# A change to a kernel

A Trainium2 kernel in Tile. Each change is traced through the code before it is run; then its result is given, and at the end why.

## The inputs

From the reference program:

~~~python
D_MODEL = 1024
BATCH = 1
SEQ = 1024
DEPTH = 2
GRID_W = 64
CTX_LEN = 256
HEAD = 64
D_RWKV = D_MODEL // 2
H_RWKV = D_RWKV // HEAD
D_CONV = D_MODEL // 4
D_FOUR = D_MODEL - D_RWKV - D_CONV
FOUR_GROUP = 64
G_FOUR = D_FOUR // FOUR_GROUP
LORA_W = 64
LORA_A = 64
LORA_G = 128
D_RWKV_IN = 3 * D_RWKV + 2 * LORA_W + 2 * LORA_A + LORA_G
RWKV_SPLITS = (D_RWKV, 2 * D_RWKV, 3 * D_RWKV, 3 * D_RWKV + LORA_W, 3 * D_RWKV + 2 * LORA_W,
               3 * D_RWKV + 2 * LORA_W + LORA_A, 3 * D_RWKV + 2 * LORA_W + 2 * LORA_A)
D_IN = D_RWKV_IN + 3 * D_CONV + D_FOUR
CONV_W = 3
N_GROUPS = 4
EXPERTS_PER_GROUP = 8
N_EXPERTS = N_GROUPS * EXPERTS_PER_GROUP
TOP_K = 2
D_EXPERT = D_MODEL // 2
MOE_BLOCK = 128
RMS_EPS = 1e-6
GN_EPS = 64e-5
kernel_name = "hybrid_rwkv7_shortconv_fourier_hmoe_dit"
_drawn_inputs = setup_inputs
def setup_inputs(seed: int = 0) -> dict:
    key = jax.random.key(seed)
    k = jax.random.split(key, 32)
    f32 = jnp.float32
    L, D = DEPTH, D_MODEL
    def nrm(i, shape, s):
        return jax.random.normal(k[i], shape, f32) * s
    return {
        "x": nrm(0, (BATCH, SEQ, D), 1.0),
        "c": nrm(1, (BATCH, D), 1.0),
        "ctx": nrm(2, (BATCH, CTX_LEN, D), 1.0),
        "c_ctx": nrm(3, (D,), 1.0),
        "ada_w": nrm(4, (L, D, 6 * D), 0.5 * D ** -0.5),
        "ada_b": nrm(5, (L, 6 * D), 0.02),
        "norm1_g": 1.0 + nrm(6, (L, D), 0.05),
        "norm2_g": 1.0 + nrm(7, (L, D), 0.05),
        "w_in": nrm(8, (L, D, D_IN), D ** -0.5),
        "mu_shift": jax.random.uniform(k[9], (L, D_RWKV_IN), f32),
        "decay_w0": jax.random.uniform(k[10], (L, 2, D_RWKV), f32, -6.0, -1.0),
        "decay_w2": nrm(11, (L, 2, LORA_W, D_RWKV), 0.5 * LORA_W ** -0.5),
        "iclr_a0": nrm(12, (L, 2, D_RWKV), 0.1),
        "iclr_a2": nrm(13, (L, 2, LORA_A, D_RWKV), 0.5 * LORA_A ** -0.5),
        "gate_g2": nrm(14, (L, LORA_G, D_RWKV), LORA_G ** -0.5),
        "k_k": 0.85 + nrm(15, (L, D_RWKV), 0.05),
        "k_a": 1.0 + nrm(16, (L, D_RWKV), 0.05),
        "r_k": nrm(17, (L, H_RWKV, HEAD), 0.1),
        "gn_w": 1.0 + nrm(18, (L, D_RWKV), 0.05),
        "gn_b": nrm(19, (L, D_RWKV), 0.02),
        "conv_w": nrm(20, (L, CONV_W, D_CONV), 0.5),
        "conv_gain": 1.0 + nrm(21, (L, D_CONV), 0.05),
        "four_gain": 1.0 + nrm(22, (L, D_FOUR), 0.05),
        "w_out": nrm(23, (L, D, D), D ** -0.5),
        "router_g_w": nrm(24, (L, D, N_GROUPS), D ** -0.5),
        "router_g_b": nrm(25, (L, N_GROUPS), 0.01),
        "router_e_w": nrm(26, (L, D, N_EXPERTS), D ** -0.5),
        "router_e_b": nrm(27, (L, N_EXPERTS), 0.01),
        "exp_gate": nrm(28, (L, N_EXPERTS, D, D_EXPERT), D ** -0.5),
        "exp_up": nrm(29, (L, N_EXPERTS, D, D_EXPERT), D ** -0.5),
        "exp_down": nrm(30, (L, N_EXPERTS, D_EXPERT, D), D_EXPERT ** -0.5),
        "final_g": 1.0 + nrm(31, (D,), 0.05),
    }
def setup_inputs(seed=0):
    import zlib
    import numpy as np
    out = dict(_drawn_inputs(seed))
    spreads = {}
    factors = {'decay_w2': 4.782,
     'iclr_a0': 5.141,
     'k_a': 2.698,
     'gn_w': 4.719,
     'gn_b': 7.865,
     'conv_gain': 3.537,
     'four_gain': 3.595,
     'router_g_b': 20.278,
     'router_e_b': 21.201,
     'norm2_g': 2.686}
    for name, (base, spread) in spreads.items():
        noise = np.random.default_rng([zlib.crc32(name.encode()), seed]).standard_normal(out[name].shape)
        drawn = base * np.exp(spread * noise) if base else spread * noise
        out[name] = __import__('jax').numpy.asarray(drawn.astype(out[name].dtype))
    for name, factor in factors.items():
        out[name] = (out[name] * factor).astype(out[name].dtype)
    return out
~~~

## The kernel

This version passes the check below. Parts that the changes do not touch are left out, as marked.

~~~python
import math
import numpy as np
from contextlib import nullcontext
import concourse.bass as bass
import concourse.tile as tile
import concourse.bacc as bacc
from concourse import mybir
F32 = mybir.dt.float32
F32R = mybir.dt.float32r
I32 = mybir.dt.int32
U32 = mybir.dt.uint32
AF = mybir.ActivationFunctionType
OP = mybir.AluOpType
AX = mybir.AxisListType
PSUM = bass.MemoryType.PSUM
DRAM = bass.MemoryType.DRAM
P = 128
D = 1024
L = 1024
LC = 256
T = L + LC
NT = T // P
KD = D // P
DEPTH = 2
# ... lines 25 to 28 left out
C = 64
NCH = T // C
CC = math.exp(-0.5)
EPS = 1e-6
# ... lines 33 to 40 stand in the diff
Q = 32 * C + 32
U_ = 2 * Q
VOFF = {}
_o = 0
for _n, _w in (("g1", 8), ("mu", 15), ("w0", 8), ("a0", 8), ("kk", 4), ("ka", 4), ("rk", 4), ("gnw", 4),
               ("gnb", 4), ("cw", 6), ("cg", 2), ("fg", 2), ("g2", 8), ("ab", 48)):
    VOFF[_n] = (_o, _w)
# ... lines 48 to 63 stand in the diff
        for ins, w in points:
            self.left += w * n / total
            first = True
            while self.cost is not None and self.left > self.cost / 2:
                self.left -= self.cost
                self.one(self.tc.issue_after(ins) if first else nullcontext())
                first = False
    def free(self, n=1e9, until=None):
        while self.cost is not None and n > 0 and not (until and until()):
            n -= self.cost
            self.one(nullcontext())
class K:
    def __init__(self, tc, a):
        self.tc, self.nc, self.a = tc, tc.nc, a
# ... lines 78 to 81 left out
        return self.sp.tile(shape, dt, name="ld", bufs=NL)
    def hl(self, shape, dt):
        return self.sp.tile(shape, dt, name="hl", bufs=NH)
    def wk(self, shape, dt):
        return self.sb.tile(shape, dt, name="wk", bufs=NW)
    def st(self, shape, dt):
        return self.sc.tile(shape, dt, name="st", bufs=NS)
    def xg(self):
        return self.sb.tile([P, D], F32, name="xg", bufs=3)
    def split(self, hi, lo, src, eng=None):
        nc = self.nc
        nc.scalar.activation(hi, src, AF.Copy)
        (eng or nc.vector).tensor_tensor(lo, src, hi.bitcast(F32), op=OP.subtract)
    def consts(self, pool):
        nc, a = self.nc, self.a
        self.ident = pool.tile([P, P], F32, name="ident")
# ... lines 98 to 105 left out
        self.hsel2 = pool.tile([P, 2], F32, name="hsel2")
# ... lines 107 to 126 left out
    def ada(self, cols, wt, bt, ps, dst=None):
        nc, a = self.nc, self.a
        st = {}
# ... lines 130 to 141 left out
        def work(k, ws):
            if k == 0:
                st["ps"] = ps()
            for q, p in enumerate(part):
                nc.tensor.matmul(st["ps"][p, :], self.cc[:, k, :], ws[q // 2][:, q % 2 * 512:q % 2 * 512 + 512],
                                 start=(k == 0), stop=(k == KD - 1))
            if k < KD - 1:
                return
            b = st["b"]
            for q, (p, (l, cs)) in enumerate(zip(part, half)):
                nc.vector.tensor_tensor(b[p, :], st["ps"][p, :], b[p, :], op=OP.add)
                if dst is None:
                    nc.sync.dma_start(self.mod[l][:, cs], b[p, :])
                    continue
                pt = ps()
                for j in range(4):
                    nc.tensor.matmul(pt[:, 2 * j:2 * j + 2], b[p, j * P:(j + 1) * P], self.ident[p, p], start=True,
                                     stop=True)
                nc.vector.tensor_copy(dst[:, 4 * q:4 * q + 4].rearrange("p q s -> p (q s)"), pt[:, :8])
        return [(lambda k=k: loads(k), lambda ws, k=k: work(k, ws)) for k in range(KD)]
    def norm_tile(self, xt, sp, n=D):
        nc = self.nc
        sq = sp.tile([P, n], F32, name="nrm_sq")
        ss = sp.tile([P, 1], F32, name="nrm_ss")
        nc.scalar.activation(sq, xt, AF.Square, accum_out=ss)
        sd = sp.tile([P, 1], F32, name="nrm_sd")
        nc.scalar.activation(sd, ss, AF.Sqrt, bias=self.eps[:, 0:1], scale=1.0 / n)
# ... lines 169 to 171 left out
    def begin(self, l):
        tc, nc = self.tc, self.nc
        self.hp = tc.alloc_tile_pool(name="hp", bufs=1, reuse_waits="tile")
        self.hh = self.hp.tile([P, KD, T], F32R, name="hh")
        self.hl_ = self.hp.tile([P, KD, T], F32R, name="hl")
        self.n1 = tc.alloc_tile_pool(name="n1", bufs=2, reuse_waits="tile")
        self.n1p = tc.alloc_tile_pool(name="n1p", bufs=2, space=PSUM, reuse_waits="tile")
        self.am = self.n1.tile([P, 8, 2], F32, name="am", bufs=1)
        self.vt = self.vts[l]
# ... lines 181 to 185 left out
        hp = self.hp
        wr = hp.tile([P, KD, P], F32, name="wr")
        self.nc.sync.dma_start(wr, self.a["w_in"][l, j])
        wh = hp.tile([P, KD, P], F32R, name="wh", bufs=2)
# ... lines 190 to 197 left out
    def norm1(self, t0, xs):
        nc = self.nc
        n, w = len(xs), 1 if t0 < 2 else 0
        for k in range(KD):
# ... lines 202 to 204 left out
            hf = self.n1.tile([P, 512], F32, name="hf", bufs=3)
            if k % 2:
                nc.scalar.activation(hf[:, :n * P], ps[:, :n * P], AF.Identity, bias=self.mc[:, k, w:w + 1],
                                     scale=self.am[:, k, w:w + 1])
# ... lines 209 to 211 left out
            sl = slice(t0 * P, (t0 + n) * P)
            self.split(self.hh[:, k, sl], self.hl_[:, k, sl], hf[:, :n * P], nc.gpsimd if k % 4 == 3 else None)
    def start(self, x):
        nc, tc = self.nc, self.tc
        self.begin(0)
        wp = tc.alloc_tile_pool(name="ad", bufs=2, side="right", reuse_waits="tile")
        pp = tc.alloc_tile_pool(name="adp", bufs=1, space=PSUM, reuse_waits="tile")
        w_a = lambda: wp.tile([P, 1024], F32, name="w", bufs=6)
        p_a = lambda: pp.tile([P, 512], F32, name="ps", bufs=2)
        b_a = lambda: wp.tile([P, 512], F32, name="b", bufs=2)
        mc = self.ada([(0, 0), (0, D)], w_a, b_a, p_a, self.mc)
        xs = []
        for t in range(NT):
            xt = wp.tile([P, D], F32, name="xt", bufs=NT)
            nc.sync.dma_start(xt, x[t * P:(t + 1) * P, :])
            r = self.norm_tile(xt, wp)
            nc.vector.tensor_scalar(xt, xt, r, None, op0=OP.mult)
            xs.append(xt)
            for loads, work in mc[t:t + 1]:
                work(loads())
        self.scales()
        for j in (12, 13):
            self.pre[j] = self.weights(0, j)
        for t0, n in ((0, 2), (2, 4), (6, 4)):
            self.norm1(t0, xs[t0:t0 + n])
        for cols in ([(0, 2 * D), (0, 3 * D)], [(0, 4 * D)]):
            for loads, work in self.ada(cols, w_a, b_a, p_a):
                work(loads())
        for p in (pp, wp):
            p.release()
        self.begun()
    def inproj(self, l, last):
        nc, tc, a = self.nc, self.tc, self.a
        t0_, ns = (2, 1) if last else (0, 2)
        tl = slice(t0_ * P, T)
        hh, hl = self.hh, self.hl_
# ... lines 248 to 254 stand in the diff
        nc.vector.tensor_scalar(oka, self.vec("ka", 0, 4), -1.0, 1.0, op0=OP.mult, op1=OP.add)
        wah = sp.tile([P, 2, 8], F32, name="wah")
        nc.vector.tensor_scalar(wah[:, 0], self.vec("w0", 0, 8), 0.5, None, op0=OP.mult)
        nc.vector.tensor_scalar(wah[:, 1], self.vec("a0", 0, 8), 0.5, None, op0=OP.mult)
        rst = un.tile([P, HT], F32, name="rst")
        nc.vector.memset(rst, 1.0)
        nc.vector.memset(rst.rearrange("q (u t) -> q u t", t=C)[:, :, 0:1], 0.0)
        msk = un.tile([P, 2, 2, P], F32, name="msk")
        nc.sync.dma_start(msk, a["amask"])
        w2 = un.tile([P, 512], F32, name="w2")
        a2 = un.tile([P, 512], F32, name="a2")
        nc.sync.dma_start(w2, a["decay_w2"][l])
        nc.sync.dma_start(a2, a["iclr_a2"][l])
        zs = sp.tile([P, T], F32, name="zs")
        nc.gpsimd.memset(zs, 0.0)
# ... lines 270 to 296 stand in the diff
            nc.sync.dma_start(sl[1:P:4, :, :-1], zl[1:P:4, :, 1:])
            nc.sync.dma_start(zs[2:P:4, LC + 64:], z[2:P:4, LC:T - 64])
            nc.sync.dma_start(zs[3:P:4, LC:T - 64], z[3:P:4, LC + 64:])
            if ctx:
# ... lines 301 to 304 left out
            ts = slice(0, T) if ctx else slice(LC, T)
            nc.scalar.activation(z[:, ts], z[:, ts], AF.Copy, scale=om[:, j:j + 1])
            nc.vector.scalar_tensor_tensor(z[:, ts], zs[:, ts], self.vec("mu", j), z[:, ts], op0=OP.mult, op1=OP.add)
            return z
# ... lines 309 to 323 stand in the diff
                n = 5
                ps = bank()
                for t in range(n):
                    for e in range(2):
                        nc.tensor.matmul(ps[64 * e:64 * e + 64, t * P:(t + 1) * P],
                                         inv[:, t0 + t, e:e + 1].to_broadcast([P, 64]), self.ident,
                                         start=True, stop=True)
                sl = slice(t0 * P, (t0 + n) * P)
                nc.vector.scalar_tensor_tensor(kk[:, sl], k[:, sl], self.vec("kk", p), ps[:, :n * P], op0=OP.mult,
                                               op1=OP.mult)
            return kk
        cv = lambda t, hf: t[:, hf * HT:(hf + 1) * HT].rearrange("q (c t) -> q c t", t=C)
        flat = lambda v: v.rearrange("q c t -> q (c t)")
        def gates(p, hf, d, lw, la):
            t0 = hf * HT
            hs = slice(64 * d, 64 * d + 64)
            sg = un.tile([P, HC, C], F32, name="sg")
            aa = un.tile([P, HC, C], F32, name="aa")
            for i, (w, src, dst) in enumerate(((w2, lw, sg), (a2, la, aa))):
                ps = bank().rearrange("q (h t) -> q h t", h=2)[:, :, :320]
# ... lines 344 to 350 stand in the diff
            rev = slice(None, None, -1) if d else slice(None)
            nc.vector.tensor_tensor_scan(flat(sg)[:, rev], rst, flat(sg)[:, rev], 0.0, op0=OP.mult, op1=OP.add)
            E = un.tile([P, HC, C], F32, name="E")
            Ei = un.tile([P, HC, C], F32, name="Ei")
            nc.scalar.activation(E, sg, AF.Exp, scale=-CC)
            nc.scalar.activation(Ei, sg, AF.Exp, scale=CC)
            return aa, E, Ei
        def factors(p, hf, d, r, k, kk, g, kds):
            aa, E, Ei = g
            rev = slice(None, None, -1) if d else slice(None)
            e0 = 0 if d else C - 1
            nc.vector.tensor_copy(self.wc[d][:, p, hf * HC:(hf + 1) * HC], E[:, :, e0])
            kd = un.tile([P, HC, C], F32, name="kd", bufs=2)
# ... lines 364 to 370 left out
            lo, hi = slice(0, 64), slice(64, 128)
# ... lines 372 to 382 left out
            if d == 1:
                nc.gpsimd.tensor_tensor(kds[0], kds[0], kds[1], op=OP.add)
                nc.gpsimd.tensor_tensor(kds[0], kds[0], cv(r, hf), op=OP.mult)
                nc.sync.dma_start(self.prD[p][:, hf * HT:(hf + 1) * HT], flat(kds[0]))
            return ar, bk
        def attn(p, hf, d, ar, bk):
            GR = ((0, 5), (5, 5))
            half = lambda e: slice(64 * e, 64 * e + 64)
            img = slice(hf * HC, (hf + 1) * HC)
            for e in range(2):
                h, o = half(e), half(1 - e)
                X = un.tile([P, 2, HC, C], F32, name="X", bufs=2)
                for c0, n in GR:
                    ps = bank()
                    pv = ps.rearrange("q (c s t) -> q c s t", s=2, t=C)[:, :n]
# ... lines 398 to 404 stand in the diff
                sn = "q s (n c) t -> q (s n) (c t)"
                for v, rows in ((ar[h], h), (X[o], o)):
                    nc.sync.dma_start(self.rlD[d][e][img, rows, p, :].rearrange("m q x -> q m x"),
                                      v.rearrange(sn, c=2))
                nc.sync.dma_start(self.abD[d][hf * 5:hf * 5 + 5, h, 1, p, :].rearrange("n q x -> q n x"),
                                  X[h, 1].rearrange("q (n c) t -> q n (c t)", c=2))
                m = (((p * 2 + hf) * 2 + d) * 2 + e) * HC
                nc.sync.dma_start(self.mats(self.gD, m, HC), X[h, 0])
            for c0, n in GR:
                ps = bank()
# ... lines 415 to 421 stand in the diff
                nc.sync.dma_start(self.btD[d][ch, :, p, :].rearrange("c q x -> q c x"), bt[:, :n])
        def inverse(u0, n, eng, tags=("gt", "tmp", "zt")):
            j0, n = u0 * 4 * HC, n * 4 * HC
            gt = un.tile([P, 32, 32], F32, name=tags[0])[:n]
            nc.sync.dma_start(gt, self.diag(self.gD, j0, n))
            nc.gpsimd.memset(gt.rearrange("q s t -> q (s t)")[:, 0:1024:33], 1.0)
            for j in range(30, 0, -1):
                w = 31 - j
                tmp = un.tile([P, 256], F32, name=tags[1])[:n]
# ... lines 431 to 433 left out
                eng.tensor_tensor(gt[:, 0:j, j + 1:32], gt[:, 0:j, j + 1:32], tv, op=OP.add)
            xt = un.tile([P, 32, 32], F32, name=tags[2])[:n]
# ... lines 436 to 444 stand in the diff
            lo, hi = slice(0, 32), slice(32, 64)
            for e, (r, o) in enumerate(ro):
# ... lines 447 to 486 stand in the diff
                nc.vector.scalar_tensor_tensor(y[:, s0 + 1:s0 + n], z[:, s0:s0 + n - 1], self.vec("cw", i),
# ... lines 488 to 494 stand in the diff
            for y in ys:
                z = sp.tile([P, T], F32, name="r", bufs=2)
                nc.scalar.activation(z[:, tl], y[:, tl], AF.Square)
                sq.append(z)
            ps = bank()
            for t in range(t0_, NT):
                for i in range(2):
                    nc.tensor.matmul(ps[:, t:t + 1], sq[i][:, t * P:(t + 1) * P], self.ones[:, 0:1], start=(i == 0),
                                     stop=(i == 1))
            inv = sp.tile([P, NT, 2], F32, name="inv", bufs=2).rearrange("q t e -> q (t e)")[:, t0_:NT]
            nc.scalar.activation(inv, ps[:, t0_:NT], AF.Sqrt, bias=self.eps[:, 0:1], scale=1.0 / 256)
            nc.vector.reciprocal(inv, inv)
            for c0 in range(t0_, NT, 5):
                n = min(5, NT - c0)
                ps = bank()
                for t in range(n):
                    nc.tensor.matmul(ps[:, t * P:(t + 1) * P], inv[:, c0 - t0_ + t:c0 - t0_ + t + 1].to_broadcast([P, P]),
                                     self.ident, start=True, stop=True)
                sl = slice(c0 * P, (c0 + n) * P)
                for i in range(2):
                    nc.vector.scalar_tensor_tensor(ys[i][:, sl], ys[i][:, sl], self.vec("cg", i), ps[:, :n * P],
                                                   op0=OP.mult, op1=OP.mult)
# ... lines 517 to 524 stand in the diff
                h = n // 2
                fw, bw = f[:, s0 + 1:s0 + h], f[:, s0 + n - 1:s0 + h:-1]
                nc.vector.tensor_tensor(pe[:, o + 1:o + h], fw, bw, op=OP.add)
# ... lines 528 to 531 left out
            nt = 4 if last else 5
            xc = sp.tile([P, 5, 2, P], F32, name="v")
            for t0 in range(0, nt, 4):
                ps = bank()
                n = min(4, nt - t0)
                for t in range(n):
                    for q, src in enumerate((pe, po)):
                        nc.tensor.matmul(ps[:, (2 * t + q) * P:(2 * t + q + 1) * P], src[:, (t0 + t) * P:(t0 + t + 1) * P],
                                         cs_[0][:, q * P:(q + 1) * P], start=True, stop=True)
                nc.scalar.activation(xc[:, t0:t0 + n].rearrange("q t s c -> q (t s c)"), ps[:, :256 * n], AF.Copy)
# ... lines 542 to 547 left out
            nc.scalar.activation(xe[:, :ns].rearrange("q s c -> q (s c)"), ps[0:1, :P * ns], AF.Copy)
            nc.scalar.dma_start(self.xeD[:, :ns, i * P:(i + 1) * P], xe[:, :ns])
        def gate():
            zo = yield from shifted(14, "v", 1, not last)
# ... lines 552 to 571 stand in the diff
                ys.append((yield from conv(i)))
            conv_norm(ys)
            cs_.append(sp.tile([P, T], F32, name="zs"))
            nc.sync.dma_start(cs_[0][:, :256], a["dft_ch"])
# ... lines 576 to 588 stand in the diff
            if hf == 0 and d == 0:
                kk = heads(p, rks[p][1], invs[p])
# ... lines 591 to 618 stand in the diff
        xcs, st = [], {}
        def first():
# ... lines 621 to 625 left out
            st["xe"] = xe = sp.tile([1, 2, 256], F32, name="xe", bufs=1)
            nc.sync.dma_start(xe[:, :ns], self.xeD[:, :ns])
            st["alt"] = sp.tile([P, 2], F32, name="alt", bufs=1)
            nc.sync.dma_start(st["alt"], a["alt_c"])
            st["altr"] = sp.tile([1, 2, P], F32, name="altr", bufs=1)
            nc.sync.dma_start(st["altr"], a["alt_r"])
        def finish(ps_u, v, m, n=2):
# ... lines 633 to 639 left out
            sq = sp.tile([P, 256], F32, name="RH", bufs=2)
# ... lines 641 to 649 left out
        def middle(_):
# ... lines 651 to 662 left out
            st["mid"] = mid = sp.tile([P, 2, 2], F32, name="mid", bufs=1)
            for i in range(2):
                nc.vector.tensor_scalar(mid[:, :ns, i], ps[:, :ns, i], self.vec("fg", i), None, op0=OP.mult)
        SEGS = ((LC, L, (0, 1, 2, 3), "dft_l"), (0, LC, (4,), "dft_c"))
# ... lines 667 to 671 left out
        def rows(s, lt, dt):
            s0, N, tiles, _ = SEGS[s]
# ... lines 674 to 687 left out
            last = lt == n - 1
# ... lines 689 to 695 left out
            if last:
                nc.vector.tensor_copy(fz[:, 1, :, 0], mid[:, s])
            t0 = s0 + lt * P
            nc.sync.dma_start(self.oT[6:8, :, t0:t0 + P].rearrange("i q t -> q i t"), fz[:, 0, :, :P])
            f = 0 if last else 1
# ... lines 701 to 704 left out
    def fill(self, work):
        ready = []
        for i in range(len(work)):
# ... lines 708 to 713 stand in the diff
    @staticmethod
    def diag(t, b, n):
        return bass.AP(tensor=t.tensor, offset=t.offset + b * Q, ap=[[Q, n], [C, 32], [1, 32]])
    def scan(self, l, last):
        nc, a = self.nc, self.a
        sp, pp = self.sc, self.scp
# ... lines 720 to 724 left out
        def half(e):
            return slice(64 * e, 64 * e + 64)
        def load(d, n):
# ... lines 728 to 730 left out
            for e in range(2):
                RL = ld([P, 2, 4, 2, C], F32)
# ... lines 733 to 736 left out
            AB = ld([P, 2, 4, 2, C], F32)
            nc.sync.dma_start(AB.rearrange("q s p c t -> q (s p c t)"), self.abD[d][hg].rearrange("q s p x -> q (s p x)"))
            ABs[d, n] = AB
            BT = ld([P, 2, 4, 2, C], F32)
# ... lines 741 to 745 left out
        def values(d, n):
            VS = self.st([P, 2, 2, 4, C], F32)
            VSs[d, n] = VS
            t0 = 2 * seq[d][n] * C
            for e in range(2):
                nc.sync.dma_start(VS[half(1 - e), :, e].rearrange("q c p d -> q c (p d)"),
                                  self.vE[e][t0:t0 + 2 * C, :].rearrange("(c q) d -> q c d", q=C))
        def step(d, n, i):
            RL, BT, AB = RLs[d, n], BTs[d, n], ABs[d, n]
# ... lines 755 to 757 left out
            VS = VSs[d, n]
            RS = pp.tile([P, 2, 4, C], F32, name="pR", bufs=2)
            YU = pp.tile([P, 2, 4, C], F32, name="pU", bufs=2)
            for p in range(4):
                for e in range(2):
                    mm = nc.tensor.matmul(RS[half(e), 0, p, :], RL[e][:, 0, p, c, :], VS[:, c, e, p, :],
                                          start=(p == 0), stop=True, skip_group_check=True)
            if read:
                for p in range(4):
                    for e in range(2):
                        mm = nc.tensor.matmul(YU[half(e), 0, p, :], RL[e][:, 1, p, c, :], VS[:, c, e, p, :],
                                              start=(p == 0), stop=False, skip_group_check=True)
            self.pace.point(mm, W_SCAN[0])
            RH = sp.tile([P, 4, C], F32, name="RH", bufs=2)
            nc.scalar.activation(RH, RS[:, 0], AF.Copy)
            for p in range(4):
                for e in range(2):
                    h = half(e)
                    mm = nc.tensor.matmul(YU[h, 1, p, :], AB[h, 0, p, c, :], RH[h, p, :],
# ... lines 777 to 781 left out
            if nxt is not None:
                for p in range(4):
                    for e in range(2):
                        mm = nc.tensor.matmul(RS[half(e), 1, p, :], BT[:, c, p, e, :], VS[:, c, e, p, :],
# ... lines 786 to 793 left out
            if read:
# ... lines 795 to 800 left out
                nc.scalar.activation(yt, YU[:, 0], AF.Copy)
# ... lines 802 to 807 left out
        for n in range(10):
            if n + 1 < 10:
                for d in range(2):
                    load(d, n + 1)
# ... lines 812 to 817 stand in the diff
        g2 = sp.tile([P, 512], F32, name="g2", bufs=1)
        nc.sync.dma_start(g2, a["gate_g2"][l])
        blk = sp.tile([P, 4, P], F32, name="blk", bufs=1)
        nc.vector.memset(blk, 0.0)
        for h in range(2):
            for p in range(4):
                hs = slice(64 * h, 64 * h + 64)
                nc.vector.tensor_scalar(blk[hs, p, hs], self.ones[hs, 0:64], self.vec("rk", p)[hs], None, op0=OP.mult)
        def readout(t):
            tk = slice(t * P, (t + 1) * P)
            bufs = [self.ld([P, 2, 512], F32) for _ in range(2)]
# ... lines 829 to 861 left out
            for p in range(4):
                nc.scalar.activation(o[:, p, :], ps[:, p, :], AF.Identity, bias=self.vec("gnb", p),
                                     scale=self.vec("gnw", p))
# ... lines 865 to 871 left out
    def outproj(self, l, last, xin, xmid, hx, readout, route):
        nc, a = self.nc, self.a
        sp, pp = self.sp, self.pp
# ... lines 875 to 896 left out
        def project(t, ot, md):
            tk = slice(t * P, (t + 1) * P)
            oo = [self.wk([P, KD, P], F32R) for _ in range(2)]
            self.split(oo[0], oo[1], ot, nc.gpsimd)
            xt = self.ld([P, D], F32)
            nc.sync.dma_start(xt, xin[tk, :])
            m = self.wk([P, D], F32)
            for n in range(2):
                fs = slice(n * 512, (n + 1) * 512)
                ps = pp.tile([P, 512], F32, name="pA", bufs=2)
                for k in range(KD):
                    for i, (o, w_) in enumerate(((0, 0), (0, 1), (1, 0))):
                        nc.tensor.matmul(ps, oo[o][:, k, :], w[k][w_][:, fs], start=(k == 0 and i == 0),
                                         stop=(k == KD - 1 and i == 2))
                nc.vector.tensor_tensor(m[:, fs], ps, md[0][:, fs], op=OP.mult)
                nc.vector.tensor_tensor(xt[:, fs], xt[:, fs], m[:, fs], op=OP.add)
            nc.sync.dma_start(xmid[tk, :], xt)
            ss = sp.tile([P, 1], F32, name="mean", bufs=2)
            nc.scalar.activation(m, xt, AF.Square, accum_out=ss)
            r = sp.tile([P, 1], F32, name="var", bufs=2)
            nc.scalar.activation(r, ss, AF.Sqrt, bias=self.eps[:, 0:1], scale=1.0 / D)
            nc.vector.reciprocal(r, r)
            nc.vector.scalar_tensor_tensor(m, xt, r, md[2], op0=OP.mult, op1=OP.mult)
            nc.gpsimd.tensor_tensor(m, m, md[1], op=OP.add)
            nc.sync.dma_start(hx[tk, :], m)
            return m
# ... lines 923 to 943 left out
        ots, md, prev = {}, None, None
# ... lines 945 to 947 left out
        for j, pair in enumerate(pairs):
            if j == 0 or pairs[j - 1] == (0, 1):
                md = modulation(1 if pair == (0, 1) else 0)
            for i, t in enumerate(pair):
# ... lines 952 to 962 left out
                prev = (t, h, i)
# ... lines 964 to 966 left out
    def router(self, last, R):
        nc, a = self.nc, self.a
        sp, pp = self.sp, self.pp
# ... lines 970 to 1123 left out
        sp, pp = self.sp, self.pp
# ... lines 1125 to 1199 left out
        for _ in x.load:
# ... lines 1201 to 1238 left out
    def combine(self, l, last, xmid, yb, R, xout, xts):
        nc, a = self.nc, self.a
        sp, sb = self.n1, self.sb
# ... lines 1242 to 1249 left out
        xs, t0 = [], 2 if last else 0
        for t in range(2 if last else 0, NT):
# ... lines 1252 to 1279 left out
            if t % 2:
                self.norm1(t0, xs)
                t0, xs = t + 1, []
# ... lines 1283 to 1288 left out
    I = {k: np.asarray(v) for k, v in inputs.items()}
# ... lines 1290 to 1322 left out
    I = {k: np.asarray(v) for k, v in inputs.items()}
# ... lines 1324 to 1337 left out
    I = {k: np.asarray(v) for k, v in inputs.items()}
# ... lines 1339 to 1349 left out
def trace(tc, a, out):
# ... lines 1351 to 1357 left out
    k.abD = [dram(f"abD{d}", [NCH // 2, P, 2, 4, 2 * C]) for d in range(2)]
    k.btD = [dram(f"btD{d}", [NCH, P, 4, P]) for d in range(2)]
    k.prD, k.vT = dram("prD", [4, P, T]), dram("vT", [4, P, T])
    k.vE = [dram(f"vE{e}", [T, 256]) for e in range(2)]
# ... lines 1362 to 1371 left out
    cp = tc.alloc_tile_pool(name="const", bufs=1)
    k.consts(cp)
    vts = []
    for l in range(DEPTH):
        vts.append(cp.tile([P, NV], F32, name=f"vt{l}"))
# ... lines 1377 to 1379 left out
    R = {"gate": cp.tile([P, NT, 2], F32, name="gate"), "gat": cp.tile([P, nb], I32, name="gat"),
# ... lines 1381 to 1383 left out
    for l in range(DEPTH):
        last = l == DEPTH - 1
# ... lines 1386 to 1397 stand in the diff
        k.outproj(l, last, xs[l], xmid, hx, readout, route)
        primary()
        xts = k.experts(l, hx, yb, R, finish, xmid, 2 if last else 0)
        k.scp.release()
        k.pp.release()
        k.sp.release()
        if last:
            k.n1 = tc.alloc_tile_pool(name="n1", bufs=2, reuse_waits="tile")
        else:
            k.begin(l + 1)
        k.combine(l, last, xmid, yb, R, out if last else xs[1], xts)
        if last:
# ... lines 1410 to 1428 left out
~~~

## The check

Each version is built for the chip and then run in the instruction-level simulator with its race detector on. The run must end, and the outputs must be finite and agree with the reference within bounds. A version can fail by a data race, a semaphore race, a deadlock, NaN or inf, wrong values, a read of memory that it has not written, or a refusal by the build. The simulator fills memory that was never written with NaN and refuses most reads of bytes that still belong to an earlier tile. Tile gives a tile its slot at its first write; tiles of one tag take their slots in the order in which the code first writes them, while other ready work may be reordered; a deadlock over slots is found when the kernel is built.

## Change 1, to the kernel above

~~~diff
--- before.py
+++ after.py
@@ -33,8 +33,8 @@
 GN_EPS = 64e-5
 NCK = [(0, 256), (256, 512), (768, 512)]
 SEG = [(0, LC), (LC, L)]
-W_GATE, W_ATTN, W_MERGE = (4, 16), 4, [3] * 12 + [8, 40, 12, 20]
-Q_FIRST, Q_UNIT, Q_TAIL, Q_SCAN = 60, 42, 200, 250
+W_GATE, W_ATTN, W_MERGE = (4, 16), 4, 3
+Q_FIRST, Q_UNIT, Q_TAIL, Q_SCAN, Q_LATE = 60, (40, 32), (40, 20), 8, 50
 W_SCAN = (3, 3, 4)
 NL, NH, NW, N2, NS = 14, 16, 9, 2, 14
 HT, HC = T // 2, NCH // 2
@@ -48,16 +48,28 @@
     _o += _w
 NV = _o
 class Pace:
-    def __init__(self, tc, stream):
-        self.tc, self.stream, self.points, self.left = tc, stream, [], 0.0
+    def __init__(self, tc):
+        self.tc, self.points, self.left, self.later, self.last = tc, [], 0.0, [], None
+        self.open = False
+    def start(self, stream):
+        self.stream = stream
         self.cost = next(stream)
     def point(self, mm, weight):
         self.points.append((mm.ins, weight))
+    def defer(self, n, fn):
+        self.later.append([n, fn])
+    def after(self):
+        return self.tc.issue_after(self.last)
     def one(self, ctx):
+        cost = self.cost
         try:
             self.cost = self.stream.send(ctx)
         except StopIteration:
             self.cost = None
+        for x in self.later:
+            x[0] -= cost
+        while self.later and not self.open and (self.cost is None or self.later[0][0] <= 0):
+            self.later.pop(0)[1]()
     def feed(self, n):
         points, self.points = self.points, []
         total = sum(w for _, w in points)
@@ -248,7 +260,9 @@
         sp = tc.alloc_tile_pool(name="ip", bufs=1, reuse_waits="tile")
         un = tc.alloc_tile_pool(name="un", bufs=1, side="right", reuse_waits="tile")
         pp = tc.alloc_tile_pool(name="ipp", bufs=1, space=PSUM, reuse_waits="tile")
+        qp = tc.alloc_tile_pool(name="ipq", bufs=1, space=PSUM, reuse_waits="tile")
         up = tc.alloc_tile_pool(name="unp", bufs=1, space=PSUM, side="right", reuse_waits="tile")
+        pace = Pace(tc)
         om = sp.tile([P, 15], F32, name="om")
         nc.vector.tensor_scalar(om, self.vec("mu", 0, 15), -1.0, 1.0, op0=OP.mult, op1=OP.add)
         oka = sp.tile([P, 4], F32, name="oka")
@@ -270,27 +284,34 @@
         bk_ = [up, 2]
         def bank():
             return bk_[0].tile([P, 1024], F32, name="ps1", bufs=bk_[1])
-        def project(j, ctx=True):
+        def project(j, use, ctx=True):
             wh, wl = self.pre.pop(j) if j in self.pre else self.weights(l, j)
-            out = []
             for c0, n in NCK if ctx else NCK[1:]:
-                ps = pp.tile([P, 512], F32, name="pb", bufs=2)
+                ps = None
                 for k in range(KD):
                     for i, (w, h) in enumerate(((wh, hh), (wh, hl), (wl, hh))):
                         with (yield n / 512):
-                            nc.tensor.matmul(ps[:, :n], w[:, k, :], h[:, k, c0:c0 + n], start=(k == 0 and i == 0),
-                                             stop=(k == KD - 1 and i == 2))
-                out.append((ps[:, :n], c0, n))
-            return out
-        def evac(dst, pieces, scale=1.0):
-            for ps, c0, n in pieces:
-                nc.scalar.activation(dst[:, c0:c0 + n], ps, AF.Copy, scale=scale)
-        def times(dst, pieces):
-            for ps, c0, n in pieces:
-                nc.vector.tensor_tensor(dst[:, c0:c0 + n], dst[:, c0:c0 + n], ps, op=OP.mult)
+                            if ps is None:
+                                ps = pp.tile([P, 512], F32, name="pb", bufs=2)
+                                pace.open = True
+                            mm = nc.tensor.matmul(ps[:, :n], w[:, k, :], h[:, k, c0:c0 + n], start=(k == 0 and i == 0),
+                                                  stop=(k == KD - 1 and i == 2))
+                        pace.last = mm.ins
+                use(ps[:, :n], slice(c0, c0 + n))
+                pace.open = False
+        def evac(new):
+            dst = []
+            def use(ps, sl):
+                if not dst:
+                    dst.append(new())
+                nc.scalar.activation(dst[0][:, sl], ps, AF.Copy)
+            return dst, use
+        def times(dst):
+            return lambda ps, sl: nc.vector.tensor_tensor(dst[:, sl], dst[:, sl], ps, op=OP.mult)
         def shifted(j, name, bufs=1, ctx=True):
-            z = (un if name == "la" else sp).tile([P, T], F32, name=name, bufs=bufs)
-            evac(z, (yield from project(j, ctx)))
+            dst, use = evac(lambda: (un if name == "la" else sp).tile([P, T], F32, name=name, bufs=bufs))
+            yield from project(j, use, ctx)
+            z = dst[0]
             zl = z[:, LC:].rearrange("p (r c) -> p r c", c=64)
             sl = zs[:, LC:].rearrange("p (r c) -> p r c", c=64)
             nc.sync.dma_start(sl[0:P:4, :, 1:], zl[0:P:4, :, :-1])
@@ -309,15 +330,19 @@
         def norms(p, k):
             sq = sp.tile([P, T], F32, name="v")
             nc.scalar.activation(sq, k, AF.Square, scale=self.vec("kk", p))
-            ps = pp.tile([P, 512], F32, name="pb", bufs=2)
-            for t in range(NT):
-                nc.tensor.matmul(ps[:, 2 * t:2 * t + 2], sq[:, t * P:(t + 1) * P], self.hsel2, start=True, stop=True)
-            inv = sp.tile([P, NT, 2], F32, name="inv", bufs=2)
-            invf = inv.rearrange("q t e -> q (t e)")
-            nc.scalar.activation(invf, ps[:, :2 * NT], AF.Sqrt)
-            nc.vector.tensor_scalar(invf, invf, 1e-12, None, op0=OP.max)
-            nc.vector.reciprocal(invf, invf)
-            return inv
+            def late():
+                ps = pp.tile([P, 512], F32, name="pb", bufs=2)
+                for t in range(NT):
+                    with pace.after() if t == 0 else nullcontext():
+                        nc.tensor.matmul(ps[:, 2 * t:2 * t + 2], sq[:, t * P:(t + 1) * P], self.hsel2, start=True,
+                                         stop=True)
+                inv = sp.tile([P, NT, 2], F32, name="inv", bufs=2)
+                invf = inv.rearrange("q t e -> q (t e)")
+                nc.scalar.activation(invf, ps[:, :2 * NT], AF.Sqrt)
+                nc.vector.tensor_scalar(invf, invf, 1e-12, None, op0=OP.max)
+                nc.vector.reciprocal(invf, invf)
+                invs.append(inv)
+            pace.defer(Q_LATE, late)
         def heads(p, k, inv):
             kk = un.tile([P, T], F32, name="kk")
             for t0 in range(0, NT, 5):
@@ -344,7 +369,7 @@
                 for q in range(2):
                     mm = nc.tensor.matmul(ps[:, q], w[hs, p * P:(p + 1) * P],
                                           src[hs, t0 + 320 * q:t0 + 320 * (q + 1)], start=True, stop=True)
-                self.pace.point(mm, W_GATE[i])
+                pace.point(mm, W_GATE[i])
                 nc.scalar.activation(flat(dst).rearrange("q (h t) -> q h t", h=2), ps, AF.Tanh,
                                      bias=wah[:, i, 4 * d + p:4 * d + p + 1], scale=0.5)
                 nc.vector.tensor_scalar(dst, dst, 0.5, 0.5, op0=OP.mult, op1=OP.add)
@@ -398,7 +423,7 @@
                     for c in range(n):
                         mm = nc.tensor.matmul(pv[:, c], bk[h, c0 + c].rearrange("q s t -> q (s t)"), ar[h, :, c0 + c, :],
                                               start=True, stop=True)
-                    self.pace.point(mm, W_ATTN)
+                    pace.point(mm, W_ATTN)
                     mv = msk[:, d, e].rearrange("q (s t) -> q s t", s=2)
                     nc.vector.tensor_tensor(X[:, :, c0:c0 + n].rearrange("q s c t -> q c s t"), pv,
                                             mv[:, None].to_broadcast([P, n, 2, C]), op=OP.mult)
@@ -415,7 +440,7 @@
                 for c in range(n):
                     mm = nc.tensor.transpose(ps[:, c * P:(c + 1) * P], bk[:, c0 + c].rearrange("q s t -> q (s t)"),
                                              self.ident)
-                self.pace.point(mm, W_ATTN)
+                pace.point(mm, W_ATTN)
                 bt = un.tile([P, 5, P], F32, name="bt", bufs=2)
                 nc.scalar.activation(bt[:, :n].rearrange("q c t -> q (c t)"), ps[:, :n * P], AF.Copy)
                 ch = slice(hf * HC + c0, hf * HC + c0 + n)
@@ -436,9 +461,9 @@
             nc.scalar.activation(xt, gt.rearrange("q i a -> q a i"), AF.Copy)
             nc.sync.dma_start(self.diag(self.xD, j0, n), xt)
             nc.sync.dma_start(self.diag(self.gD, j0, n), gt)
-        def merge(u, tag, psum=None):
+        def merge(u, new):
             p, hf, d = units[u]
-            mt = un.tile([P, 1024], F32, name=tag[0], bufs=tag[1])
+            mt = new()
             AM = mt[:, :HC * C].rearrange("q (u t) -> q u t", t=C)
             XP = mt[:, HC * C:HC * C + HC * 32].rearrange("q (u t) -> q u t", t=32)
             ro = [(slice(64 * e, 64 * e + 32), slice(64 * e + 32, 64 * e + 64)) for e in range(2)]
@@ -447,40 +472,48 @@
                 m = (2 * u + e) * HC
                 nc.sync.dma_start(AM[64 * e:64 * e + 64], self.mats(self.gD, m, HC))
                 nc.sync.dma_start(XP[r], self.mats(self.xD, m, HC)[lo, :, lo])
-            for st in range(2):
-                pq = (psum or up.tile)([P, 512], F32, name="pq", bufs=2)[:, :HC * 32].rearrange("q (u t) -> q u t", t=32)
-                for c in range(HC):
-                    for r, o in ro:
+            def work(ctx):
+                for st in range(2):
+                    pq = qp.tile([P, 512], F32, name="pq", bufs=2)[:, :HC * 32].rearrange("q (u t) -> q u t", t=32)
+                    for c in range(HC):
+                        for r, o in ro:
+                            with ctx:
+                                if st == 0:
+                                    mm = nc.tensor.matmul(pq[o, c, :], AM[r, c, hi], XP[r, c, :], start=True, stop=True)
+                                else:
+                                    mm = nc.tensor.matmul(pq[r, c, :], XP[o, c, :], AM[o, c, hi], start=True, stop=True)
+                            ctx = nullcontext()
+                    pace.point(mm, W_MERGE)
+                    for e, (r, o) in enumerate(ro):
                         if st == 0:
-                            mm = nc.tensor.matmul(pq[o, c, :], AM[r, c, hi], XP[r, c, :], start=True, stop=True)
+                            nc.scalar.activation(XP[o], pq[o], AF.Copy)
                         else:
-                            mm = nc.tensor.matmul(pq[r, c, :], XP[o, c, :], AM[o, c, hi], start=True, stop=True)
-                self.pace.point(mm, W_MERGE[u])
-                for e, (r, o) in enumerate(ro):
-                    if st == 0:
-                        nc.scalar.activation(XP[o], pq[o], AF.Copy)
-                    else:
-                        nc.scalar.activation(AM[r, :, hi], pq[r], AF.Copy)
-            nc.scalar.dma_start(self.abD[d][hf * 5:hf * 5 + 5, :, 0, p, :].rearrange("n q x -> q n x"),
-                              AM.rearrange("q (n c) t -> q n (c t)", c=2))
+                            nc.scalar.activation(AM[r, :, hi], pq[r], AF.Copy)
+                nc.sync.dma_start(self.abD[d][hf * 5:hf * 5 + 5, :, 0, p, :].rearrange("n q x -> q n x"),
+                                  AM.rearrange("q (n c) t -> q n (c t)", c=2))
+            return work
         def values(p):
             zo = yield from shifted(8 + p, "v")
             nc.sync.dma_start(self.vT[p], zo)
-            for t0 in range(0, NT, 4):
-                n = min(4, NT - t0)
-                ps = pp.tile([P, 512], F32, name="pb", bufs=2).rearrange("q (t e d) -> q t e d", e=2, d=C)
-                for t in range(n):
-                    nc.tensor.transpose(ps[:, t].rearrange("q e d -> q (e d)"), zo[:, (t0 + t) * P:(t0 + t + 1) * P],
-                                        self.ident)
-                vt = un.tile([P, 4, 2, C], F32, name="bt", bufs=2)
-                nc.scalar.activation(vt[:, :n], ps[:, :n], AF.Copy)
-                for e in range(2):
-                    nc.sync.dma_start(self.vE[e][t0 * P:(t0 + n) * P, p * C:(p + 1) * C].rearrange("(t q) d -> q t d", q=P),
-                                      vt[:, :n, e, :])
+            def late():
+                for t0 in range(0, NT, 4):
+                    n = min(4, NT - t0)
+                    ps = pp.tile([P, 512], F32, name="pb", bufs=2).rearrange("q (t e d) -> q t e d", e=2, d=C)
+                    for t in range(n):
+                        with pace.after() if t == 0 else nullcontext():
+                            nc.tensor.transpose(ps[:, t].rearrange("q e d -> q (e d)"),
+                                                zo[:, (t0 + t) * P:(t0 + t + 1) * P], self.ident)
+                    vt = un.tile([P, 4, 2, C], F32, name="bt", bufs=2)
+                    nc.scalar.activation(vt[:, :n], ps[:, :n], AF.Copy)
+                    for e in range(2):
+                        nc.sync.dma_start(self.vE[e][t0 * P:(t0 + n) * P, p * C:(p + 1) * C].rearrange(
+                            "(t q) d -> q t d", q=P), vt[:, :n, e, :])
+            pace.defer(Q_LATE, late)
         def conv(i):
-            z = sp.tile([P, T], F32, name="r", bufs=2)
-            evac(z, (yield from project(17 + i, not last)))
-            times(z, (yield from project(19 + i, not last)))
+            dst, use = evac(lambda: sp.tile([P, T], F32, name="r", bufs=2))
+            yield from project(17 + i, use, not last)
+            z = dst[0]
+            yield from project(19 + i, times(z), not last)
             y = sp.tile([P, T], F32, name="k", bufs=2)
             nc.vector.tensor_scalar(y[:, tl], z[:, tl], self.vec("cw", 2 + i), None, op0=OP.mult)
             for s0, n in SEG[1:] if last else SEG:
@@ -488,7 +521,7 @@
                                                y[:, s0 + 1:s0 + n], op0=OP.mult, op1=OP.add)
                 nc.vector.scalar_tensor_tensor(y[:, s0:s0 + n - 1], z[:, s0 + 1:s0 + n], self.vec("cw", 4 + i),
                                                y[:, s0:s0 + n - 1], op0=OP.mult, op1=OP.add)
-            times(y, (yield from project(15 + i, not last)))
+            yield from project(15 + i, times(y), not last)
             return y
         def conv_norm(ys):
             sq = []
@@ -517,8 +550,9 @@
             for i in range(2):
                 nc.sync.dma_start(self.oT[4 + i][:, tl], ys[i][:, tl])
         def fourier(i):
-            f = sp.tile([P, T], F32, name="lw")
-            evac(f, (yield from project(21 + i, not last)))
+            dst, use = evac(lambda: sp.tile([P, T], F32, name="lw"))
+            yield from project(21 + i, use, not last)
+            f = dst[0]
             pe = sp.tile([P, T], F32, name="k", bufs=2)
             po = sp.tile([P, T], F32, name="k", bufs=2)
             for s, (s0, n, o) in enumerate(((LC, L, 0), (0, LC, 512))[:ns]):
@@ -552,20 +586,18 @@
             nc.scalar.activation(zo, zo, AF.Sigmoid)
             nc.sync.dma_start(self.lgT, zo)
         cs_, rks, invs = [], [], []
-        def keys(p):
+        def streams(p):
             r = yield from shifted(p, "r", 2, not last)
+            yield from values(p)
             k = yield from shifted(p + 4, "k", 2)
             rks.append((r, k))
-            invs.append(norms(p, k))
+            norms(p, k)
         def stream():
             lw.append((yield from shifted(12, "lw")))
             nc.scalar.activation(lw[0], lw[0], AF.Tanh)
             lw.append((yield from shifted(13, "la")))
-            yield from values(0)
-            yield from keys(0)
-            for p in range(1, 4):
-                yield from keys(p)
-                yield from values(p)
+            for p in range(4):
+                yield from streams(p)
             yield from gate()
             ys = []
             for i in range(2):
@@ -576,13 +608,18 @@
             for i in range(2):
                 yield from fourier(i)
         lw = []
-        pace = self.pace = Pace(tc, stream())
+        self.pace = pace
+        units = [(p, hf, d) for p in range(4) for hf in range(2) for d in range(2)]
+        pace.start(stream())
         pace.free(until=lambda: invs)
         pace.free(Q_FIRST)
-        units = [(p, hf, d) for p in range(4) for hf in range(2) for d in range(2)]
-        prev = None
+        zt = lambda: un.tile([P, 1024], F32, name="zt")
+        x2 = lambda: un.tile([P, 1024], F32, name="X", bufs=2)
+        prev, merging = None, None
         for u, (p, hf, d) in enumerate(units):
             pace.free(until=lambda: len(invs) > p)
+            if merging:
+                merging(pace.after())
             g = gates(p, hf, d, *lw)
             if prev is not None:
                 attn(*prev)
@@ -591,28 +628,44 @@
             if d == 0:
                 kds = []
             prev = (p, hf, d) + factors(p, hf, d, *rks[p], kk, g, kds)
-            if u in (6, 9, 12, 14):
-                for i in range(3):
-                    merge((6, 9, 12, 14).index(u) * 3 + i, ("zt", 1))
+            if u >= 6:
+                merging = merge(u - 6, zt)
             if u in (3, 6, 9, 12):
                 inverse(u - 3, 3, nc.gpsimd)
             if u == 14:
                 inverse(12, 2, nc.gpsimd)
-            pace.feed(Q_UNIT)
+            pace.feed(Q_UNIT[last])
+        merging(pace.after())
         attn(*prev)
         inverse(14, 2, nc.vector, ("ar", "sg", "zt"))
-        for u in (12, 13, 14, 15):
-            merge(u, ("X", 2))
-        pace.feed(Q_TAIL)
+        mg = [merge(12, x2), merge(13, x2), merge(11, zt)]
+        pace.feed(Q_TAIL[0])
+        for m in mg:
+            m(pace.after())
+        mg = [merge(10, x2)]
+        pace.feed(Q_TAIL[1])
+        mg[0](pace.after())
+        pace.points = []
         up.release()
         un.release()
         def beside():
+            v = lambda: sp.tile([P, T], F32, name="lw")
+            pace.feed(Q_SCAN)
+            yield
+            for u in (15, 14):
+                m = merge(u, v)
+                for k in range(2):
+                    pace.feed(Q_SCAN)
+                    yield
+                m(pace.after())
+            qp.release()
             bk_[:] = [tc.alloc_tile_pool(name="ips", bufs=1, space=PSUM, reuse_waits="tile"), 1]
-            pace.feed(Q_SCAN)
-            pace.free()
+            while pace.cost is not None:
+                pace.feed(Q_SCAN)
+                yield
             for p_ in (bk_[0], pp, sp, self.hp):
                 p_.release()
-        return beside
+        return beside()
     def fourier2(self, last, sp, pp):
         nc, a = self.nc, self.a
         ns, nt = (1, 4) if last else (2, 5)
@@ -708,6 +761,7 @@
             while len(ready) <= min(i + 1, len(work) - 1):
                 ready.append(work[len(ready)][0]())
             work[i][1](ready[i])
+            yield
     @staticmethod
     def mats(t, m, n):
         return bass.AP(tensor=t.tensor, offset=t.offset + m * U_, ap=[[C, C], [U_, n], [1, C]])
@@ -812,6 +866,7 @@
             for i in range(2):
                 for d in range(2):
                     step(d, n, i)
+                    yield
     def reader(self, l):
         nc, a = self.nc, self.a
         sp, pp = self.sp, self.scp
@@ -1386,12 +1441,19 @@
         beside = k.inproj(l, last)
         k.sc = tc.alloc_tile_pool(name="sc", bufs=2, side="right", reuse_waits="tile")
         k.scp = tc.alloc_tile_pool(name="scp", bufs=1, space=PSUM, side="right", reuse_waits="tile")
-        k.scan(l, last)
-        beside()
-        k.sp = tc.alloc_tile_pool(name="w", bufs=2, reuse_waits="tile")
-        k.pp = tc.alloc_tile_pool(name="wp", bufs=1, space=PSUM, reuse_waits="tile")
-        readout = k.reader(l)
-        k.fill(k.fourier2(last, k.sp, k.pp))
+        fill = None
+        for _ in k.scan(l, last):
+            if fill is None:
+                if next(beside, True) is None:
+                    continue
+                k.sp = tc.alloc_tile_pool(name="w", bufs=2, reuse_waits="tile")
+                k.pp = tc.alloc_tile_pool(name="wp", bufs=1, space=PSUM, reuse_waits="tile")
+                readout = k.reader(l)
+                fill = k.fill(k.fourier2(last, k.sp, k.pp))
+            next(fill, None)
+        assert fill is not None
+        for _ in fill:
+            pass
         k.sc.release()
         k.sb = tc.alloc_tile_pool(name="v", bufs=2, side="right", reuse_waits="tile")
         route, primary, finish = k.router(last, R)
~~~

### Trace

1. Hunks in order.
   - Constants: `W_MERGE` becomes 3, the quotas change, `Q_LATE` is 50.
   - `Pace` gains `defer`, `after`, `open`.
   - `inproj` adds PSUM pool `ipq`.
   - `project` allocates tag `pb` (2 slots) at its first matmul and calls `use` per piece. `evac` allocates its destination at the first piece.
   - `norms` defers its `hsel2` matmuls, which read `sq` (tag `v`) and write a `pb` tile.
   - `merge` splits into loads and work. Its tiles come from `zt`, `X` or `lw`, its PSUM from `qp`.
   - `values` defers its transposes.
   - `conv` and `fourier` use the new `evac`.
   - `keys` becomes `streams` (r, v, k).
   - The unit loop merges one unit per trip.
   - `beside`, `scan` and `fill` become generators, and the layer loop interleaves them.

2. PSUM banks. `ipp` has 2 tiles of 2 KiB (2 banks), `ipq` 2, and `ps1` is 4 KiB times 2 (4 banks), so 8. During the scan `pR` and `pU` take 2 each beside `ipp` and `ipq`, again 8. After `qp.release()`, `ips` takes 2 in place of `ipq`. The banks fit.

3. Merge against inverse. Does each merge read a finished inverse? At u=6 `merge(0)` follows `inverse(0,3)` of u=3. At u=9 `merge(3)` follows the inverse of u=6, and at u=15 `merge(9)` follows that of u=12. The tail does 12, 13, 11, 10, then 15 and 14. All 16 units appear once, each after its inverse.

4. Tag `zt`, one slot. At u=6 `merge(0)` loads its tile, then `inverse(3,3)` wants `zt` for `xt`, while merge 0's matmuls are emitted only at u=7. Is that a cycle? Those matmuls need merge 0's loads, a `qp` slot and `pace.last`, none of which comes from `xt` of inverse(3,3). They are ready work and may run ahead of the blocked write. No cycle.

5. `bank()` after `up.release()`. Stream cost in layer 0: a full projection is 24·(0.5+1+1)=60. Projections 12 and 13 give 120, four `streams` give 720 (total 840), the gate reaches 900 and the convs 1260. The loop has consumed about 350+60+16·40=1050, then 60 in the tail and 40 in `beside` before `bk_` is replaced: 1150. `conv_norm` comes at 1260. In the last layer the figures are about 1070 against 1128. No call reaches the released pool.

6. Scan trips: 10·2·2=40 yields. Layer 0 has about 230 left after `qp.release()`, or 29 feeds of 8, plus 5 earlier yields. Exhaustion falls near trip 35, so `fill` is set.

7. Deferral of `values`. `late` is queued with 50, less the 1 of the current matmul, so 49. The k projection has pieces of 12, 24 and 24. The count runs out in piece 3, where `pace.open` is True, so `late` is emitted at its end, after `norms` has written `sq = sp.tile([P, T], F32, name="v")`. Pool `ip` has bufs=1, so `sq` waits for `zo`. The transposes need `pb` slots freed by the k evacuations, which write tag `k` rather than `v`. Nothing there waits for `sq`; this closes.

8. Deferral of `norms` for p=0..2. It counts down over the next r projection (60 in layer 0), whose destination is tag `r`. `late` is emitted at the end of r's piece 3, before the next v tile. In the last layer r costs 48, so `late` falls after v's first piece. That piece's evacuation waits for `sq`, but only one `pb` slot is then held; the other is freed by r's last evacuation and `late` takes it. It closes with one slot to spare.

9. Deferral of `norms(3, k)`. What follows is `yield from gate()`, with `zo = yield from shifted(14, "v", 1, not last)`. The destination is tag `v` again, one slot, still held by `sq` until `late` reads it. In layer 0 the count is 49 at the gate's start. After piece 1 (12) it is 37, after piece 2 (24) it is 13, and it passes zero inside piece 3 with `open` True. `late` is emitted only after piece 3's `use`.

10. The slots for that trip. Writing order in tag `pb` is g1, g2, g3, then `late`'s `ps`. g1 and g2 take both slots. g1's evacuation is the first write of `zo`, so it needs `sq` released. g2's evacuation writes the same `zo`, so it is blocked too. g3's first matmul needs g1's or g2's slot, and so waits on them. `late`'s `ps` comes after g3 in the tag, and `with pace.after()` also places its first matmul behind g3's last.

11. The loop closes: `sq` is released only by `late`'s matmuls; they wait for g3; g3 waits for g1's evacuation; that waits for `sq`. Could reordering free it, as in step 4? The same-tag order of `pb` and the edge from `issue_after` both forbid `late` before g3. Could `late` pop early through `self.cost is None`? The convs still follow, so the stream has not ended.

12. Last layer. The gate costs 48 (pieces 24, 24), leaving 1. The first matmul of projection 17 exhausts it while open, so `late` follows that piece. Order: g1, g2, conv piece 1, `late`. The conv piece needs g1's slot, which gives the same cycle.

13. In the old code `norms` issued its matmuls at once, before the gate's `pb` tiles, so `sq` had no late reader.

14. Weighing. Banks, merge order, `bank()` and scan trips close. The cycle over tag `v` and tag `pb` at the gate holds on every schedule, since it rests on slot order and piece counts. It is expected to appear as a slot deadlock found while the kernel is built, in layer 0, ahead of any numeric result.

Verdict before the run: it deadlocks (chance of passing: 6 in 100).

### Result

The version deadlocked.

~~~text
DeadlockException: Deadlock detected!
Tile zs_6886 (needed by I-6887, InstDMACopy from kernel.py::607) is waiting for a slot of tag 'zs' (without tag= or offset=, a tile's tag is its name) of pool 'ip' (bufs=1); all of that tag's slots are held by zs_708.
Tile wr_4719 (needed by I-4720, InstDMACopy from kernel.py::200) is waiting for a slot of tag 'wr' (without tag= or offset=, a tile's tag is its name) of pool 'hp' (bufs=1); all of that tag's slots are held by wr_4393.
Tile v_3684 (needed by I-3685, InstActivation from kernel.py::307) is waiting for a slot of tag 'v' (without tag= or offset=, a tile's tag is its name) of pool 'ip' (bufs=1); all of that tag's slots are held by v_3626.
Tile wh_4395 (needed by I-4397, InstActivation from kernel.py::105) is waiting for a slot of tag 'wh' (without tag= or offset=, a tile's tag is its name) of pool 'hp' (bufs=2); all of that tag's slots are held by wh_3630, wh_3892.
Tile pb_3854 (needed by I-3855, InstMatmult from kernel.py::297) is waiting for a slot of tag 'pb' (without tag= or offset=, a tile's tag is its name) of pool 'ipp' (bufs=2); all of that tag's slots are held by pb_3659, pb_3686.
Tile zt_4070 (needed by I-4071, InstDMACopy from kernel.py::473) is waiting for a slot of tag 'zt' (without tag= or offset=, a tile's tag is its name) of pool 'un' (bufs=1); all of that tag's slots are held by zt_3832.
If the tiles on a line above must be live at the same time, raise bufs= for their tag or give some of them another tag.
  line 1487, in kernel: with tile.TileContext(nc, schedule_with_timeline_sim=True) as tc:
~~~

## Trying a fix

Steps 9 to 11 found it. `v_3626` is `sq` of `norms(3, k)`, `v_3684` the gate's `zo`; `pb_3659` and `pb_3686` are g1 and g2, and `pb_3854` is g3. The last deferral must expire within g1, leaving a `pb` slot for `late`.

~~~diff
--- before.py
+++ after.py
@@ -343,5 +343,5 @@
                 nc.vector.reciprocal(invf, invf)
                 invs.append(inv)
-            pace.defer(Q_LATE, late)
+            pace.defer(Q_LATE if p < 3 else 10, late)
         def heads(p, k, inv):
             kk = un.tile([P, T], F32, name="kk")
~~~

For p=3 the count starts the gate at 9 and g1 costs 12, or 24 in the last layer, so `late` follows g1 in both. g1 holds one `pb` slot while `late` takes the slot of k's last piece, reads `sq` and frees `v`. In the last layer `invs` fills about 48 earlier, so the stream enters the scan with more left: roughly 180 after `qp.release()`, some 28 trips of 40. A hidden fault in the tail or the interleaved scan is the main risk. Chance of passing: 69 in 100.

The patched version passed the check.

The run confirms that `late` after g1 removes the cycle and that no second fault shows in either layer; it was not run on a chip. The patch cures the fault but gives up most of the last deferral. "must expire within g1" is too narrow: expiring before g1 also serves. "takes the slot of k's last piece" is false: `values(3)`'s transposes use `pb` in between. Steps 7 and 8 leave p<3 closing.

## Why change 1 failed

The rule, from the check's text, decides the case: tiles of one tag are first written in code order. A deferred last read therefore needs its `pb` slot before the tiles whose evacuations wait for it hold every slot of the tag; one such tile, g1, may come first. Before the change, `norms` issued its matmuls at once, so the gate's pieces came behind them in `pb`. The `wr`, `wh`, `zs` and `zt` lines are likely consequences.

On a chip. The build stops while the instructions are being ordered, so no program exists and nothing reaches a chip.

The trace in hindsight. The verdict was right, by the right cause; steps 9 to 11 decided it.

Step 5 is false at "about 1070". In the last layer `free(until=lambda: len(invs) > p)` moves the stream on at unit 8 to about 684 and at unit 12 to about 864. Four units of 32, the tail's 60 and five feeds of 8 bring it to about 1090, still under 1128. In the patched version unit 12 starts at about 816, which gives about 1044.

The `zt` line does not reopen step 4, because the patched version leaves that code alone and passes. The second cycle, which step 12 places in the last layer, was not reported by itself; there too the patched version emits `late` after the gate's first piece.

To carry over. When a tile's last reads are deferred past later code, find the next writer that needs its slot and check that the reads get their PSUM slot before that writer's blocked evacuations hold every slot. Do this at each place the deferral ends up, above all where the sequence changes after the last repeated unit.
